# A change to a kernel

A Trainium2 kernel in raw Bass for eight cores. Each change is traced through the code before it is run; then its result is given, and at the end why.

## The inputs

From the reference program:

~~~python
D_MODEL = 1024
BATCH = 8
SEQ = 2048
DEPTH = 2
DEC_BATCH = 128
DEC_SEQ = 1
PAST_LEN = 16384
PAGE_SIZE = 128
N_META = 16
N_MIXERS = 2
N_POOL_LAYERS = (DEPTH + 1) // 2
N_RET_LAYERS = DEPTH // 2
POOL_WINDOWS = (2, 4, 8, 16)
POOL_GROUPS = len(POOL_WINDOWS)
POOL_GROUP_DIM = D_MODEL // POOL_GROUPS
POOL_BUF = max(POOL_WINDOWS) - 1
RET_HEADS = 4
RET_KDIM = D_MODEL // RET_HEADS
RET_VDIM = 2 * D_MODEL // RET_HEADS
RET_CHUNK = 128
ROPE_BASE = 10000.0
D_FF_RAW = -(-8 * D_MODEL // 3)
D_FF = -(-D_FF_RAW // 256) * 256
EPS = 1e-6
kernel_name = 'pool_retention_hybrid_step'
def setup_inputs(seed: int = 0) -> dict:
    key = jax.random.key(seed)
    ks = jax.random.split(key, 18)
    f32 = jnp.float32
    nrm = lambda k, shape, s: jax.random.normal(k, shape, f32) * s
    return {
        'x_prompt': nrm(ks[0], (BATCH, SEQ, D_MODEL), 1.0),
        'x_sample': nrm(ks[1], (DEC_BATCH, DEC_SEQ, D_MODEL), 1.0),
        'state_pool': nrm(ks[2], (N_POOL_LAYERS, DEC_BATCH, POOL_BUF, D_MODEL), 1.0),
        'state_ret': nrm(ks[3], (N_RET_LAYERS, DEC_BATCH, RET_HEADS, RET_KDIM, RET_VDIM), 0.1),
        'meta_tokens': nrm(ks[4], (N_META, D_MODEL), 1.0),
        'norm_mix': 1.0 + nrm(ks[5], (DEPTH, D_MODEL), 0.02),
        'norm_ffn': 1.0 + nrm(ks[6], (DEPTH, D_MODEL), 0.02),
        'norm_final': 1.0 + nrm(ks[7], (D_MODEL,), 0.02),
        'w_pool': nrm(ks[8], (N_POOL_LAYERS, POOL_GROUPS, POOL_GROUP_DIM, POOL_GROUP_DIM), POOL_GROUP_DIM ** -0.5),
        'pool_scale': 1.0 + nrm(ks[9], (N_POOL_LAYERS, D_MODEL), 0.02),
        'w_ret_in': nrm(ks[10], (N_RET_LAYERS, D_MODEL, 6 * D_MODEL), D_MODEL ** -0.5),
        'ret_gn_w': 1.0 + nrm(ks[11], (N_RET_LAYERS, 2 * D_MODEL), 0.02),
        'ret_gn_b': nrm(ks[12], (N_RET_LAYERS, 2 * D_MODEL), 0.02),
        'w_ret_out': nrm(ks[13], (N_RET_LAYERS, 2 * D_MODEL, D_MODEL), (2 * D_MODEL) ** -0.5),
        'w_ffn_gate': nrm(ks[14], (DEPTH, D_MODEL, D_FF), D_MODEL ** -0.5),
        'w_ffn_up': nrm(ks[15], (DEPTH, D_MODEL, D_FF), D_MODEL ** -0.5),
        'w_ffn_down': nrm(ks[16], (DEPTH, D_FF, D_MODEL), D_FF ** -0.5),
    }
~~~

## The kernel

This version passes the check below. Parts that the changes do not touch are left out, as marked.

~~~python
import contextlib
import ml_dtypes
import numpy as np
import concourse.bass as bass
import concourse.mybir as mybir
from concourse.bass_utils import run_bass_kernel_spmd
F32 = mybir.dt.float32
BF16 = mybir.dt.bfloat16
ACT = mybir.ActivationFunctionType
ALU = mybir.AluOpType
ENGS = ('pe', 'act', 'dve', 'pool', 'sp')
NCORES = 8
EPS = 1e-6
WINS = (2, 4, 8, 16)
class Op:
    __slots__ = ('eng', 'fn', 'deps', 'signal', 'sem', 'sigval', 'is_dma', 'idx', 'gidx', 'known', 'waits', 'rawdeps', 't')
    def __init__(self, eng, fn):
        self.eng = eng
        self.fn = fn
        self.deps = set()
        self.rawdeps = set()
        self.signal = False
        self.sem = None
# ... lines 24 to 36 left out
    dims.sort(key=lambda d: -d[0])
# ... lines 38 to 47 left out
class Prog:
    def __init__(self, nc, stack, quad_tensors=()):
# ... lines 50 to 53 left out
        self.sems = {e: stack.enter_context(nc.semaphore("s_" + e)) for e in ENGS if e != 'sp'}
# ... lines 55 to 59 left out
        self.free = {e: 0.0 for e in ENGS}
        self.dma_free = {'sp': 0.0, 'pool': 0.0}
    def _keys(self, ap):
        if isinstance(ap, str):
            return [(ap, 0, 1)]
        name = ap.tensor.name
        iv = _intervals(ap)
        if name in self.psum:
            return [((name, b), 0, 1) for b in sorted({x // 2048 for lo, hi in iv for x in (lo, hi - 1)})]
        if name in self.quad:
            row = ap.ap[0][0]
            p0 = ap.offset // row
            return [((name, q), lo, hi) for q in range(p0 // 32, (p0 + ap.ap[0][1] - 1) // 32 + 1) for lo, hi in iv]
        return [(name, lo, hi) for lo, hi in iv]
    def _touch(self, key, lo, hi, op, write):
        segs = self.segs.get(key)
        if segs is None:
# ... lines 77 to 112 left out
        self.segs[key] = out
    def _touch_psum(self, key, op, write):
        st = self.segs.get(key)
        if st is None:
# ... lines 117 to 129 left out
    def _mk(self, eng, fn, ins, outs, is_dma=False, cost=None, nbytes=0):
# ... lines 131 to 176 left out
        self.free[o.eng] = t + cost
        o.t = t + cost + late
    def op(self, eng, fn, ins=(), outs=(), cost=None):
        return self._mk(eng, fn, ins, outs, cost=cost)
    def dma(self, eng, pairs, ins=(), outs=(), sem=None, is_out=False, transpose=False):
        ent = self.dma_sems.get(sem)
        if ent is None:
            s = self.stack.enter_context(self.nc.semaphore("d%d" % len(self.dma_sems)))
            ent = self.dma_sems[sem] = [s, 0]
        s = ent[0]
        def fn(h, pairs=pairs, s=s):
            for (o_ap, i_ap) in pairs:
                (h.dma_start_transpose if transpose else h.dma_start)(out=o_ap, in_=i_ap).then_inc(s, 16)
            return None
        nbytes = sum(int(np.prod([d[1] for d in i_ap.ap])) * mybir.dt.size(i_ap.dtype) for _, i_ap in pairs)
        o = self._mk(eng, fn, ins, outs, is_dma=True, nbytes=nbytes)
        ent[1] += 16 * len(pairs)
        o.sem = s
        o.sigval = ent[1]
        if is_out:
            self.out_dmas.append(o)
        return o
    def finish(self):
        o = Op('sp', lambda h: None)
        o.deps = set(self.out_dmas)
        o.idx = len(self.ops['sp'])
        o.gidx = len(self.all)
        self.ops['sp'].append(o)
        self.all.append(o)
    def _resolve(self):
        cur = {e: {} for e in ENGS}
        for o in self.all:
            K = cur[o.eng]
            need = []
            for d in sorted(o.deps, key=lambda x: -x.gidx):
# ... lines 212 to 218 left out
                K = dict(K)
# ... lines 220 to 228 left out
    def emit(self):
# ... lines 230 to 238 left out
        def run(e, h):
            for o in self.ops[e]:
                best = {}
                for d in o.waits:
                    if best.get(id(d.sem), (0, None))[0] < d.sigval:
                        best[id(d.sem)] = (d.sigval, d.sem)
                for v, sem in best.values():
                    h.wait_ge(sem, v)
                ins = o.fn(h)
                if (not o.is_dma) and o.signal:
                    ins.then_inc(o.sem, 1)
        with nc.Block() as block:
            @block.tensor
            def _(h):
                run('pe', h)
            @block.scalar
            def _(h):
                run('act', h)
            @block.vector
            def _(h):
                run('dve', h)
            @block.gpsimd
            def _(h):
                run('pool', h)
            @block.sync
            def _(h):
                run('sp', h)
class Side:
    def __init__(self, prog):
        self.p = prog
        self.tasks = []
        self.busy = False
    def _when(self, x):
        if isinstance(x, Op):
            return x.t + 0.1
        if isinstance(x, tuple):
            return x[0].t - x[1]
        return self.p.free['pe'] + (x or 0.0)
    def add(self, gen, delay=0.0, front=False):
        ent = [self._when(delay), gen]
        if front:
            self.tasks.insert(0, ent)
        else:
            self.tasks.append(ent)
        return ent
    def poll(self):
        if self.busy:
            return
        self.busy = True
        for ent in list(self.tasks):
            if ent in self.tasks and ent[0] <= self.p.free['pe']:
                try:
                    ent[0] = self._when(next(ent[1]))
                except StopIteration:
                    self.tasks.remove(ent)
        self.busy = False
    def drain(self, ent):
        self.until(lambda: ent not in self.tasks)
    def until(self, cond):
        while not cond():
            nxt = min(e[0] for e in self.tasks)
            self.p.free['pe'] = max(self.p.free['pe'], nxt)
            self.poll()
NXA, NXB = 1056, 1040
TS = 128
OFF_S, OFF_M = 1024, 1040
C_NM0, C_NM1, C_NF0, C_NF1, C_NFIN, C_PS, C_GNW, C_GNB = 0, 8, 16, 24, 32, 40, 48, 64
C_VS, C_V8, C_GE, C_GES, C_NH, C_ID = 80, 112, 116, 148, 149, 157
C_D16 = NCF1 = C_ID + 128
C_AW = C_D16 + 256
C_BSP = C_AW + 128
NCF = C_BSP + 4 * 47
B_ID, B_ONE, B_CAU, B_BAND = 0, 128, 256, 384
B_SEAM = B_BAND + 4 * 143
NCB = B_SEAM + 4 * 15
def _gammas():
    return np.log(np.float32(1.0) - np.float32(2.0) ** (-5.0 - np.arange(4, dtype=np.float32))).astype(np.float32)
def _split(n, k):
    q, r = divmod(n, k)
    out, c = [], 0
    for i in range(k):
        w = q + (1 if i < r else 0)
        out.append((c, w))
        c += w
    return out
def build_program():
    nc = bass.Bass("TRN2", target_bir_lowering=False)
    def DI(name, shape):
        return nc.dram_tensor(name, list(shape), F32, kind="ExternalInput").ap()
    def DO(name, shape):
        return nc.dram_tensor(name, list(shape), F32, kind="ExternalOutput").ap()
    xTb = DI("xTb", [1024, 1024])
    xtok = DI("xtok", [2, 1024, 1024])
    xsp = DI("xsp", [2, 32, 1024])
    csd = DI("cs", [2, 128, NXA + 1024])
    cfd = DI("cf", [128, NCF])
    cbd = nc.dram_tensor("cb", [128, NCB], BF16, kind="ExternalInput").ap()
    gbd = DI("gb", [32, 1024])
    sp_prev = DI("sp_prev", [240, 1024])
# ... lines 338 to 352 left out
    sscr = nc.dram_tensor("sscr", [4, 128, 1024], F32, kind="Internal").ap()
    c_gu = nc.dram_tensor("c_gu", [2, 22, 128, 2048], BF16, kind="Internal").ap()
    c_d = nc.dram_tensor("c_d", [2, 2, 8, 128, 1408], BF16, kind="Internal").ap()
    vscr = nc.dram_tensor("vscr", [16, 4, 512], BF16, kind="Internal").ap()
# ... lines 357 to 359 left out
    with st:
        P = Prog(nc, st)
        sd = Side(P)
        def SB(name, shape, dt):
            return st.enter_context(nc.sbuf_tensor(name, list(shape), dt))
        def PS(name, shape):
            P.psum.add(name)
            return st.enter_context(nc.psum_tensor(name, list(shape), F32))
        hA = SB("hA", [128, 8, NXA], F32)
        hB = SB("hB", [128, 8, NXB], F32)
        xn = SB("xn", [128, 8, NXA], BF16)
        NW = 7
        W = [SB("w%d" % i, [128, 2048], BF16) for i in range(NW)]
        cs = SB("cs_sb", [128, 2, NXA], F32)
        U = SB("U", [128, 22592], BF16)
        FB = [SB("fb%d" % i, [128, 1024], F32) for i in range(3)]
# ... lines 376 to 388 left out
        on = [onT[:, i, :] for i in range(3)]
# ... lines 390 to 392 left out
        cf = SB("cf_sb", [128, NCF], F32)
        cb = SB("cb_sb", [128, NCB], BF16)
# ... lines 395 to 403 left out
        causal = cb[:, B_CAU:B_CAU + 128]
        def uview(off, k, n):
            return U[:, off:off + k * n].rearrange("p (k n) -> p k n", k=k)
        Q = [uview(0, 2, NXA), uview(2112, 2, NXA)]
        K = uview(4224, 2, NXA)
        G = [uview(10496, 4, NXB), uview(6336, 4, NXB)]
        V = uview(14656, 9, 512)
        PMt = uview(19264, 8, 128)
        KD = uview(20288, 9, 256)
        def kd(hf, h, t, k=1):
            if hf == 0 or h % 2 == 0:
                return KD[:, t:t + k, :]
            return (snb, snb2)[t // 4][:].rearrange("p a (b d) -> p (a b) d", d=256)[:, t % 4:t % 4 + k, :]
        HID = uview(10496, 11, NXA)
        PX = U[:, 0:2048].bitcast(F32)
        XNT = [U[:, 2048 + i * 1024:3072 + i * 1024] for i in range(5)]
        hBf = hB[:].rearrange("p k n -> p (k n)")
        WPF = hBf[:, 0:2048]
        WPS = hBf[:, 2048:3072].bitcast(BF16)
        PRV = hBf[:, 3072:5120].rearrange("p (k n) -> p k n", k=2)
        XT = [FB[0][:], FB[1][:], FB[2][:], U[:, 20480:22528].bitcast(F32), hBf[:, 5120:6144], hBf[:, 6144:7168],
              cs[:, 0, 0:1024], cs[:, 1, 0:1024]]
        XNA = [U[:, i * 1024:(i + 1) * 1024] for i in range(8)]
        XSA = U[:, 8192:10240].bitcast(F32)
        XRAW = U[:, 16384:18432].bitcast(F32)
        XGB = U[:, 18432:20480].bitcast(F32)
        XSB = snb2[:].rearrange("p a b -> p (a b)")
        DFA = [[on[0], on[1]], [snb[:, 0, :], snb[:, 1, :]]]
        XSN = U[:, 7168:9216].bitcast(F32)
        DF = uview(9216, 2, 512)
        SQB = uview(0, 8, 1024)
        def mm(out, lhsT, rhs, start, stop, skip=False, cost=None):
            n = rhs.free_size() * (4 if rhs.dtype == F32 else 1)
            return P.op('pe', lambda h: h.matmul(out, lhsT=lhsT, rhs=rhs, start=start, stop=stop, skip_group_check=skip),
                        ins=[lhsT, rhs], outs=[out], cost=max(n, 128) / 2400.0 + 0.003 if cost is None else cost)
        def xpose(out, in_, idn, start):
            return P.op('pe', lambda h: h.matmul(out, lhsT=in_, rhs=idn, start=start, stop=False, is_transpose=True,
                                                 skip_group_check=True), ins=[in_, idn], outs=[out], cost=0.06)
        def tr(out, in_, idn):
            return P.op('pe', lambda h: h.transpose(out, in_, idn), ins=[in_, idn], outs=[out], cost=0.056)
        def act(out, in_, func, scale=1.0, bias=None, accum=None):
            ins = [in_] + [a for a in (scale, bias) if a is not None and not isinstance(a, float)]
            kw = {}
            if bias is not None:
                kw['bias'] = bias
            if accum is not None:
                kw['accum_out'] = accum
            return P.op('act', lambda h: h.activation(out=out, in_=in_, func=func, scale=scale, **kw), ins=ins,
                        outs=[out] + ([accum] if accum is not None else []))
        def acopy(out, in_):
            return P.op('act', lambda h: h.copy(out=out, in_=in_), ins=[in_], outs=[out])
        def tt(out, a, b, op, eng='dve'):
            return P.op(eng, lambda h: h.tensor_tensor(out=out, in0=a, in1=b, op=op), ins=[a, b], outs=[out])
        def ts(out, a, s1, s2, op0, op1, eng='dve'):
            ins = [a] + [s for s in (s1, s2) if s is not None and not isinstance(s, float)]
            return P.op(eng, lambda h: h.tensor_scalar(out=out, in0=a, scalar1=s1, scalar2=s2, op0=op0, op1=op1),
                        ins=ins, outs=[out])
        def stto(out, a, s, b, op0, op1):
            ins = [a, b] + ([] if isinstance(s, float) else [s])
            return P.op('dve', lambda h: h.scalar_tensor_tensor(out=out, in0=a, scalar=s, in1=b, op0=op0, op1=op1),
                        ins=ins, outs=[out])
        def copy(out, in_, eng):
            return P.op(eng, lambda h: h.tensor_copy(out=out, in_=in_), ins=[in_], outs=[out])
        def load(out, in_, sem, eng='sp', ins=()):
            return P.dma(eng, [(out, in_)], ins=list(ins), outs=[out], sem=sem)
        def xpose_dma(out, in_, sem):
            return P.dma('sp', [(out, in_)], ins=[in_], outs=[out], sem=sem, transpose=True)
        def store(out, in_, sem, eng='sp', outs=()):
            return P.dma(eng, [(out, in_)], ins=[in_], outs=list(outs), sem=sem, is_out=True)
        ring = {'b': psM, 'i': 0}
        held = []
        def room(k):
            while sum(b not in held for b in ring['b']) < k:
                yield 0.3
        taken = {}
        def idle_since(b):
            k = P._keys(b[:])[0][0]
            st = P.segs.get(k)
            assert st is None or st[0].eng != 'pe' or not st[1]
            return max(st[0].t if st else 0.0, P.free['pe']), taken.get(k, 0)
        def bank(hold=False):
            sd.poll()
            b = min((x for x in ring['b'] if x not in held), key=idle_since)
            ring['i'] += 1
            taken[P._keys(b[:])[0][0]] = ring['i']
            if hold:
                held.append(b)
            return b
        VG = (3,)
        wl = []
        wkeep, wkept, wcast = {}, {}, []
        NCAST = 24
        def plan_ffn(l, first):
            for i in range(38):
                fh, k = divmod(i, 19)
                src = w_gu[l, fh * 11 + k] if k < 11 else w_d[l, fh, k - 11]
                kept = c_gu[l, fh * 11 + k] if k < 11 else c_d[l, fh, k - 11]
                key = 'wc%d_%d' % (l, i)
                if l == 0 and i > 4 and first:
                    wkeep[len(wl)] = (kept, key)
                elif l == 0 and i > 4 or l == 1 and i < NCAST:
                    wkept[len(wl)] = key
                    if first:
                        wcast.append((src, kept, key))
                    src = kept
                wl.append(src)
        def plan_ret():
            for h in range(4):
                wl.append(w_qk[h, 0])
                wl.append(w_qk[h, 1])
                for w in (w_v, w_g) if h in VG else (w_g, w_v):
                    wl.append(w[h, 0])
                    wl.append(w[h, 1])
                for i in range(2):
                    for k in ((2, 3) if h == 3 else (h - 1,) if h else ()):
                        wl.append(w_o[k, i])
# ... lines 520 to 527 left out
        def cast_gen(pace):
            t0 = P.free['pe']
            for i, (src, dst, key) in enumerate(wcast):
                n = src.shape[-1]
                b = hBf[:, 1024 * (i % 8):1024 * (i % 8) + 1024].bitcast(BF16)[:, 0:n]
                yield P.dma('pool', [(b, src)], outs=[b], sem=('wa', i % 8))
                P.dma('sp', [(dst, b)], ins=[b], outs=[key], sem=('wb', i % 8))
                made.add(key)
                yield max(0.0, t0 + pace * (i + 1) - P.free['pe'])
            copy(hB[:, :, 1024:1040], hA[:, :, 1024:1040], 'pool')
            xload(hB, xTb, 0, 512, 0)
            xload(hB, xTb, 512, 512, 1)
        wst = {'issued': 0, 'cur': 0, 'free': list(range(NW)), 'slot': {}}
        def wpump(most=1 << 30):
            while wst['free'] and wst['issued'] < min(len(wl), most):
                j = wst['issued']
                s = wst['free'].pop(0)
                wst['slot'][j] = s
                n = wl[j].shape[-1]
                assert j not in wkept or wkept[j] in made
                P.dma('pool', [(W[s][:, 0:n], wl[j])], ins=[wkept[j]] if j in wkept else [], outs=[W[s][:, 0:n]], sem=('w', s))
                wst['issued'] += 1
        def wget():
            wpump()
            j = wst['cur']
            assert j in wst['slot'], j
            wst['cur'] += 1
            if j in wkeep:
                dst, key = wkeep[j]
                made.add(key)
                src = W[wst['slot'][j]][:, 0:dst.shape[-1]]
                P.dma('sp', [(dst, src)], ins=[src], outs=[key], sem=('wc', wst['slot'][j]))
            return j, W[wst['slot'][j]]
        def wfree(j):
            wst['free'].append(wst['slot'][j])
            wpump()
        P.op('pool', lambda h: h.memset(rs4[0][:], 1.0), outs=[rs4[0][:]])
        P.op('pool', lambda h: h.tensor_tensor(out=rs4[0][:], in0=rs4[0][:], in1=rs4[0][:], op=ALU.pow), ins=[rs4[0][:]], outs=[rs4[0][:]])
        load(XT[0], xtok[0, 0:128, :], ('px', 0))
        load(cf[:, 0:NCF1], cfd[:, 0:NCF1], 'cf')
        load(XT[1], xtok[0, 128:256, :], ('px', 1))
        load(XRAW[0:32, :], xsp[0], 'xraw')
        load(cb[:], cbd[:, :], 'cb')
        load(XT[2], xtok[0, 256:384, :], ('px', 2))
        for g in range(4):
            load(WPF[:, g * 512:g * 512 + 512], wpool_d[:, g * 512:g * 512 + 512], ('wpf', g))
        for i in range(3, 8):
            load(XT[i], xtok[0, i * 128:(i + 1) * 128, :], ('px', i))
        load(cf[:, NCF1:NCF], cfd[:, NCF1:NCF], 'cf2')
        load(PRV[:, 0, :], sp_prev[0:128, :], 'prv0')
        load(PRV[0:112, 1, :], sp_prev[128:240, :], 'prv1')
        load(XGB[0:32, :], gbd[:, :], 'xgb')
        sqlast = [None]
        def square(h, sq, m, c0, n):
            sqlast[0] = act(sq[:, m, c0:c0 + n], h[:, m, c0:c0 + n], ACT.Square)
            return sqlast[0]
        nrm = {'i': 0}
        def rsq(dst, src, eps, n, k, eng='dve'):
            ts(dst, src, eps, None, ALU.add, ALU.bypass, eng)
            return P.op('pool', lambda h: h.tensor_tensor(out=dst, in0=dst, in1=cf[0:n, C_NH:C_NH + k], op=ALU.pow),
                        ins=[dst, cf[0:n, C_NH:C_NH + k]], outs=[dst], cost=0.4 + 0.18 * k)
        xpend = []
        handoff = []
        def xn_norm(h, sq, wcol, c0, n, **kw):
            xpend.append((c0, c0 + n, sd.add(norm_gen(h, sq, wcol, c0, n, after=sqlast[0], **kw), front=True)))
            handoff.append(xpend[-1])
        def need(c0, n):
            for e in list(xpend):
                if e[0] < c0 + n and e[1] > c0:
                    sd.drain(e[2])
                    xpend.remove(e)
                    if e in handoff:
                        handoff.remove(e)
        def norm_stat(r, sq, c0, n):
            pb = bank()
            tl = [(o, min(128, n - o)) for o in range(0, n, 128)]
            for i, (o, w) in enumerate(tl):
                for c in range(8):
                    mm(pb[0:w, i:i + 1], sq[:, c, c0 + o:c0 + o + w], onesb[:, 0:1], c == 0, c == 7)
            return rsq(r[:, 0:len(tl)], pb[:, 0:len(tl)], 1024.0 * EPS, 128, len(tl))
        def norm_gen(h, sq, wcol, c0, n, after=None, final=None, stat=None, pause=None):
# ... lines 609 to 631 left out
            held.remove(pb)
        def rstat(src, n, junk, k):
            q = ssq[k % 9]
            act(junk, src, ACT.Square, accum=q[0:n, 0:1])
            return q[0:n, 1:2], rsq(q[0:n, 1:2], q[0:n, 0:1], 1024.0 * EPS, n, 1, 'pool')
        PSB = U[:, 10240:12288].bitcast(F32)
        def scale_bc():
            for i in range(2):
                pb = bank()
                for c in range(4):
                    col = cf[:, C_PS + 4 * i + c:C_PS + 4 * i + c + 1]
                    tr(pb[:, c * 128:(c + 1) * 128], col.to_broadcast([128, 128]), cf[:, C_ID:C_ID + 128])
                copy(PSB[:, i * 512:(i + 1) * 512], pb[:], 'dve')
        def scale_wpool(g):
            o = g * 512
            tt(WPS[:, o:o + 512].rearrange("p (k n) -> p k n", k=2), WPF[:, o:o + 512].rearrange("p (k n) -> p k n", k=2),
               PSB[:, g * 256:(g + 1) * 256].unsqueeze(1).to_broadcast([128, 2, 256]), ALU.mult, 'pool')
        def stat_a(i):
            if i == 8:
                r = rstat(XRAW[0:32, :], 32, XSB[0:32, :], 8)[0]
                def scale():
                    ts(XSA[0:32, :], XRAW[0:32, :], r, 32.0, ALU.mult, ALU.mult)
                    copy(XSB[0:32, :], XSA[0:32, :], 'dve')
            else:
                r = rstat(XT[i], 128, XNA[i], i)[0]
                def scale():
                    ts(XNA[i], XT[i], r, 32.0, ALU.mult, ALU.mult, 'dve' if i < 3 else 'pool')
            return scale
        def pool_a(s0, T, special, ahead, pumps=()):
            wp = WPS[:].rearrange("p (g k n) -> p g k n", g=4, k=2)
            n = 128 * T
            nt = n + (32 if special else 0)
            c0 = s0 * 128
            def front(g):
                bd = B_BAND + g * 143
                DF = DFA[g % 2]
                for j in range(2):
                    c = 2 * g + j
                    pd = bank(True)
                    cc = slice(c * 128, (c + 1) * 128)
                    for s in range(T):
                        w = min(143, n - 128 * s)
                        mm(pd[:, 128 * s:128 * s + w], XNA[s0 + s][:, cc], cb[:, bd:bd + w], s == 0, False, skip=True)
                    if s0 == 0:
                        mm(pd[:, 0:15], XSB[0:32, cc], cb[0:32, B_SEAM + g * 15:B_SEAM + g * 15 + 15], False, True, skip=True)
                    else:
                        mm(pd[:, 0:15], XNA[s0 - 1][96:128, cc], cb[96:128, bd + 128:bd + 143], False, True, skip=True)
                    gcol = cf[:, C_NM0 + c:C_NM0 + c + 1]
                    if special:
                        bs = C_BSP + g * 47
                        pp = bank()
                        mm(pp[:, 0:32], XSA[0:32, cc], cf[0:32, bs:bs + 32], True, False, skip=True)
                        for kc, kn in ((0, 128), (1, 112)):
                            off = C_AW + (kc * 4 + g) * 16
                            mm(pp[:, 32:48], PRV[0:kn, kc, cc], cf[0:kn, off:off + 16], False, kc == 1, skip=True)
                        acopy(pvs[:, j, :], pp[:, 32:48])
                        stto(DF[j][:, n:n + 16], pp[:, 0:16], gcol, pvs[:, j, :], ALU.mult, ALU.add)
                        ts(DF[j][:, n + 16:n + 32], pp[:, 16:32], gcol, None, ALU.mult, ALU.bypass)
                    x = act(DF[j][:, 0:n], pd[:, 0:n], ACT.Copy, scale=gcol)
                    held.remove(pd)
                pbs = []
                for m in range(2):
                    cm = 2 * g + m
                    cc = slice(cm * 128, (cm + 1) * 128)
                    pb = bank(True)
                    pbs.append(pb)
                    for s in range(T):
                        xpose(pb[:, 128 * s:128 * s + 128], XT[s0 + s][:, cc], cf[:, C_ID:C_ID + 128], s == 0)
                    if special:
                        xpose(pb[:, n:n + 32], XRAW[0:32, cc], cf[0:32, C_ID:C_ID + 32], False)
                return pbs, x
            def back(g, pbs):
                for m in range(2):
                    cm = 2 * g + m
                    pb = pbs[m]
                    for k in range(2):
                        mm(pb[:, 0:nt], wp[:, g, k, m * 128:(m + 1) * 128], DFA[g % 2][k][:, 0:nt], False, k == 1, skip=True)
                    copy(hA[:, cm, c0:c0 + nt], pb[:, 0:nt], 'dve')
                    held.remove(pb)
                for m in range(2):
                    cm = 2 * g + m
                    hs = hA[:, cm, c0:c0 + nt]
                    sqlast[0] = square(hA, xn, cm, c0, nt) if m == 0 and g != 1 else tt(xn[:, cm, c0:c0 + nt], hs, hs, ALU.mult)
            yield from room(4)
            nxt, x = front(0)
            late = []
            for g in range(4):
                cur = nxt
                yield x
                if g < 3:
                    yield from room(4)
                    nxt, x = front(g + 1)
                back(g, cur)
                if g == 3:
                    break
                for f in late:
                    f()
                late = [stat_a(i) for i in ahead[g:g + 1]]
                if g < len(pumps):
                    wpump(pumps[g])
            ng = norm_gen(hA, xn, C_NF0, c0, nt)
# ... lines 733 to 741 left out
        def pool_gen(h, xts, wtile):
# ... lines 743 to 749 left out
            def ld(i):
                if i < 8 and i not in loaded:
                    b = xi[0] % nx
                    xi[0] += 1
                    loaded[i] = (b, load(xts[b], xtok[1, i * 128:(i + 1) * 128, :], ('px', b)))
# ... lines 755 to 760 left out
            for blk in range(2):
# ... lines 762 to 771 left out
                for g in range(4):
                    bd = B_BAND + g * 143
                    for j in range(2):
                        c = 2 * g + j
                        pd = bank()
                        cc = slice(c * 128, (c + 1) * 128)
                        for s in range(4):
                            n = min(143, 512 - 128 * s)
                            mm(pd[:, 128 * s:128 * s + n], XNT[(4 * blk + s) % 5][:, cc], cb[:, bd:bd + n], s == 0, False, skip=True)
                        if blk == 0:
                            mm(pd[:, 0:15], XSN[0:32, cc], cf[0:32, C_BSP + g * 47 + 32:C_BSP + g * 47 + 47], False, True, skip=True)
                        else:
                            mm(pd[:, 0:15], XNT[3][96:128, cc], cb[96:128, bd + 128:bd + 143], False, True, skip=True)
                        x = act(DF[:, j, :], pd[:], ACT.Copy, scale=cf[:, C_NM0 + c:C_NM0 + c + 1])
                    yield x
                    for m in range(2):
# ... lines 788 to 801 left out
            yield 3.0
        def hadd(h, m, c0, n, pb):
            tt(h[:, m, c0:c0 + n], pb[:, 0:n], h[:, m, c0:c0 + n], ALU.add)
        sgi = [0]
        def ffn(h, blocks, exit_fn, sq, entry=3, xm=4, at_down=None, mid=None, tail=None):
            mid = mid or blocks
            tail = tail or blocks
            def gate_up(wt, ci, c0, n):
                wv = wt[:].rearrange("p (k n) -> p k n", k=8)
                need(c0, n)
                pg = bank(True)
                for k in range(8):
                    mm(pg[:, 0:n], wv[:, k, 0:128], xn[:, k, c0:c0 + n], k == 0, k == 7)
                pu = bank()
                for k in range(8):
                    mm(pu[:, 0:n], wv[:, k, 128:256], xn[:, k, c0:c0 + n], k == 0, k == 7)
                sg = sgv[sgi[0] % 4][:, 0:n]
                sgi[0] += 1
                act(sg, pg[:, 0:n], ACT.Silu)
                held.remove(pg)
                tt(HID[:, ci, c0:c0 + n], pu[:, 0:n], sg, ALU.mult)
                sd.poll()
            def down(wt, m, c0, n, last):
                wv = wt[:, 0:1408].rearrange("p (k n) -> p k n", k=11)
                pb = bank()
                for k in range(11):
                    mm(pb[:, 0:n], wv[:, k, :], HID[:, k, c0:c0 + n], k == 0, k == 10)
                hadd(h, m, c0, n, pb)
                if last:
                    square(h, sq, m, c0, n)
                sd.poll()
            for fh in range(2):
                j = 0
                while j < 11:
# ... lines 836 to 838 left out
                    for bi, (c0, n) in enumerate(bl):
                        for i, (wj, wt) in enumerate(tl):
                            gate_up(wt, j + i, c0, n)
                            if bi == len(bl) - 1:
                                wfree(wj)
                    j += ne
                last = fh == 1
                if last and at_down is not None:
                    at_down()
                m = 0
# ... lines 849 to 866 left out
        def gn_stats(po, n, eps_ap):
            s = stt[stx[0] % 3]
            stx[0] += 1
            P.op('dve', lambda h: h.bn_stats(out=s[0:n, 0:6], in_=po), ins=[po], outs=[s[0:n, 0:6]], cost=0.7)
            P.op('dve', lambda h: h.bn_aggr(out=s[0:n, 6:8], in_=s[0:n, 0:6]), ins=[s[0:n, 0:6]], outs=[s[0:n, 6:8]])
            rsq(s[0:n, 8:9], s[0:n, 7:8], eps_ap, n, 1)
            x = ts(s[0:n, 9:10], s[0:n, 6:7], s[0:n, 8:9], -1.0, ALU.mult, ALU.mult, 'pool')
            return s, x
        def gate_gen(po, n, h, eps_ap, gdst, gsrc, after=None, guard=None, freed=None):
# ... lines 876 to 981 left out
        def qk_proj(hf, h, blocks, outer):
            wk = wget()
            wq = wget()
            def one(wt, dst, c0, n):
                wv = wt[:].rearrange("p (k n) -> p k n", k=8)
                need(c0, n)
# ... lines 988 to 1069 left out
        def g_one(wt, h, i, m, c0, n):
            wv = wt[:].rearrange("p (k n) -> p k n", k=8)
            pb = bank()
            for k in range(8):
                mm(pb[:, 0:n], wv[:, k, m * 128:(m + 1) * 128], xn[:, k, c0:c0 + n], k == 0, k == 7)
            act(G[h % 2][:, 2 * i + m, c0:c0 + n], pb[:, 0:n], ACT.Silu)
            if i == 1 and m == 1:
                gdone[h] = c0 + n
            sd.poll()
        def g_proj(hf, h, blocks):
            for i in range(2):
                wj, wt = wget()
                for m in range(2):
                    for c0, n in blocks:
                        g_one(wt, h, i, m, c0, n)
                wfree(wj)
            if hf == 0:
                copy(gS[:, h, :, :], G[h % 2][:, :, 1024:1040], 'pool')
# ... lines 1088 to 1130 left out
            def past(x, d):
                return P.free['pe'] > x.t + d
# ... lines 1133 to 1156 left out
            def v_load(b, p):
                if b < nb1[0]:
                    src = vscr[b:b + 1, 2 * p:2 * p + 2, :].rearrange("o a b -> o (a b)").to_broadcast([128, 1024])
                    loads['v', b, p] = load(vA[p], src, ('vb', p), ins=['vscr%d' % h for h in (2 * p, 2 * p + 1)])
                elif b < 16 and p == 1:
                    src = vscr[b:b + 1, :, :].rearrange("o a b -> o (a b)").to_broadcast([128, 2048])
                    loads['v', b, 0] = loads['v', b, 1] = load(vB[b % 2], src, ('vb', b % 2), ins=['vscr%d' % h for h in range(4)])
# ... lines 1164 to 1171 left out
            def rows(b, q, sn, x):
                while not past(x, 1.5):
                    yield 0.2
                for c in range(2):
                    for hd in range(4):
                        mm(psU[32 * hd:32 * hd + 16, :], q[:, 2 * hd + c, :], sn[hd][:, 512 * c:512 * c + 512], False,
                           b == 15 and c == 1, skip=True)
                out[0] = b + 1
# ... lines 1180 to 1229 left out
            def col(o):
                return cf[:, o:o + 16].rearrange("p (h e) -> p e h", h=4).unsqueeze(3).to_broadcast([128, 4, 4, 16])
# ... lines 1232 to 1238 left out
        def free_a():
            return len(samp['fin']) == 3 and not any(e in sd.tasks for e in samp['fin'])
# ... lines 1241 to 1268 left out
        GAPS = (2.5, 2.5, 2.5, 1.0)
        def xload(h, xT, c0, n, k, eng='sp'):
            load(h[:, :, c0:c0 + n], xT.rearrange("(k p) n -> p k n", p=128)[:, :, c0:c0 + n], ('x', k), eng)
        FA0 = _split(NXA, 3)
# ... lines 1273 to 1275 left out
        def run_all(gen):
            for _ in gen:
                pass
        FA = [(0, 384), (384, 384), (768, 288)]
# ... lines 1280 to 1286 left out
        wpump(2)
        run_all(pool_a(0, 3, False, (3, 4, 5), (3, 4)))
        def pool_rest():
            ents = []
            for (c0, n), a in zip(FA[1:], ((3, 3, False, (6, 7)), (6, 2, True, ()))):
                def g(a=a, prev=list(ents)):
                    while any(e in sd.tasks for e in prev):
                        yield 0.3
                    yield from pool_a(*a)
                ents.append(sd.add(g()))
                xpend.append((c0, c0 + n, ents[-1]))
        pool_rest()
        def exitN(h, wcol):
            def f(bi, c0, n):
                xn_norm(h, xn, wcol, c0, n)
            return f
        ffn(hA, FA, exitN(hA, C_NM1), xn, entry=5, at_down=lambda: ring.update(b=psM + [psU]))
        load(cs[:], csd[:, :, 0:NXA].rearrange("c p n -> p c n"), 'cs')
        P.dma('sp', [(nps_prev[:, :, :], sp_prev.rearrange("(b j) d -> b j d", j=15)[:, 1:15, :])], sem='npsprev', is_out=True)
# ... lines 1306 to 1310 left out
        def stat_b():
            while pent in sd.tasks:
                yield 0.5
            for i, (c0, n) in enumerate(F512):
                for m in range(8):
                    x = act(SQB[:, m, c0:c0 + n], hB[:, m, c0:c0 + n], ACT.Square)
                    yield 1.0
                yield x
                yield norm_stat(rsB[:, i, :], SQB, c0, n)
        bent = sd.add(stat_b())
        def nB():
            sd.drain(bent)
            for i, (c0, n) in enumerate(F512):
                xpend.append((c0, c0 + n, sd.add(norm_gen(hB, None, C_NF0, c0, n, stat=rsB[:, i, :]))))
        def exitA(bi, c0, n):
            samp['fin'].append(sd.add(norm_gen(hA, SQB, C_NFIN, c0, n, after=sqlast[0], final=(yTa, 'ya'), pause=5.0)))
        ffn(hA, A3, exitA, SQB, at_down=nB, mid=F512)
        def cs_b():
            while len(stored) < 48:
                yield 0.5
            for c in range(2):
                load(cs[:, c, 0:1024], csd[c, :, NXA:NXA + 1024], ('cs', c))
                yield 0.5
        csent = sd.add(cs_b(), delay=170.0)
        ffn(hB, F512, exitN(hB, C_NM1), xn, tail=A3)
        sd.drain(csent)
        ret(1, hB, A3, _split(1024, 2), B3, exitN(hB, C_NF1))
        def exitB(bi, c0, n):
            sd.add(norm_gen(hB, xn, C_NFIN, c0, n, after=sqlast[0], final=(yTb, 'yb')), front=True)
        ffn(hB, B3, exitB, xn)
# ... lines 1341 to 1346 left out
def _const_tables():
    lg = _gammas().astype(np.float64)
    cf = np.zeros((128, NCF), np.float32)
    cb = np.zeros((128, NCB), np.float32)
# ... lines 1351 to 1361 left out
    for g, w in enumerate(WINS):
        for r in range(240):
            b, jj = divmod(r, 15)
            if jj >= 16 - w:
                cf[r % 128, C_AW + ((r // 128) * 4 + g) * 16 + b] = 1.0 / w
        s = np.arange(128)[:, None]
        t = np.arange(143)[None, :]
        cb[:, B_BAND + g * 143:B_BAND + (g + 1) * 143] = np.where((t >= s) & (t < s + w), 1.0 / w, 0.0) - (t == s)
        o = C_BSP + g * 47
        cf[0:16, o:o + 16] = np.eye(16) * (1.0 / w - 1.0)
        s = np.arange(16)[:, None]
        t = np.arange(16)[None, :]
        cf[16:32, o + 16:o + 32] = np.where((t >= s) & (t < s + w), 1.0 / np.minimum(t + 1, w), 0.0) - (t == s)
        t = np.arange(15)[None, :]
        cf[16:32, o + 32:o + 47] = np.where(t + 16 - s < w, 1.0 / w, 0.0)
        cb[16:32, B_SEAM + g * 15:B_SEAM + (g + 1) * 15] = np.where(t + 16 - s < w, 1.0 / w, 0.0)
        cb[:, B_ID:B_ID + 128] = np.eye(128)
    cb[:, B_ONE:B_ONE + 128] = 1.0
    cb[:, B_CAU:B_CAU + 128] = (j[None, :] >= j[:, None])
    theta = (1.0 / (np.float32(10000.0) ** np.linspace(0.0, 1.0, 128, dtype=np.float32))).astype(np.float32)
    pos = np.concatenate([np.arange(16, 1040), np.full(16, 16384), np.arange(0, 16), np.arange(1040, 2064)]).astype(np.float32)
# ... lines 1383 to 1385 left out
def _vec8(v):
    return np.ascontiguousarray(v.reshape(-1, 128).T)
def _pm(a):
    lead, kk, n = a.shape[:-2], a.shape[-2] // 128, a.shape[-1]
    return np.ascontiguousarray(a.reshape(*lead, kk, 128, n).swapaxes(-3, -2).reshape(*lead, 128, kk * n))
_CACHE = {}
def kernel(x_prompt, x_sample, state_pool, state_ret, meta_tokens, norm_mix, norm_ffn, norm_final,
           w_pool, pool_scale, w_ret_in, ret_gn_w, ret_gn_b, w_ret_out, w_ffn_gate, w_ffn_up, w_ffn_down):
    f = lambda a: np.asarray(a, dtype=np.float32)
    x_prompt, x_sample, state_pool, state_ret, meta_tokens = map(f, (x_prompt, x_sample, state_pool, state_ret, meta_tokens))
# ... lines 1396 to 1412 left out
    def halves(a):
        return np.concatenate([a[:, 0::2], a[:, 1::2]], axis=1)
# ... lines 1415 to 1422 left out
    for b in range(NCORES):
        xp = x_prompt[b]
        xs_ = x_sample[b * 16:(b + 1) * 16, 0, :]
        in_maps.append(dict(shared, **{
            "xTb": np.ascontiguousarray(xp[1024:2048].T),
            "xtok": np.ascontiguousarray(xp.reshape(2, 1024, 1024)),
            "xsp": np.ascontiguousarray(np.stack([np.concatenate([xs_, meta_tokens]), np.concatenate([xp[2032:2048], xp[1008:1024]])])),
            "sp_prev": np.ascontiguousarray(state_pool[0, b * 16:(b + 1) * 16].reshape(240, 1024)),
            "sret": np.ascontiguousarray(state_ret[0, b * 16:(b + 1) * 16].reshape(16, 4, 128, 1024)),
        }))
    res = run_bass_kernel_spmd(nc, in_maps, core_ids=list(range(NCORES)))
    R = res.results
# ... lines 1435 to 1452 left out
~~~

## The check

Each version is built for the chip and then run in the instruction-level simulator with its race detector on. The run must end, and the outputs must be finite and agree with the reference within bounds. A version can fail by a data race, a semaphore race, a deadlock, NaN or inf, wrong values, a read of memory that it has not written, or a refusal by the build. The simulator fills memory that was never written with NaN and refuses most reads of bytes that still belong to an earlier tile. The race detector takes semaphore waits and drains, with what follows from them, as order. Queue order serves between TensorE's matmuls and transposes, except in the row-tile case below; on another engine it does not order a compute instruction's write after an earlier compute instruction's read, whatever the distance. It also counts as data races, when nothing orders them, two engines on one PSUM bank and 32-partition quadrant, reads included; two matmuls from different row tiles of one tiling mode into one bank and quadrant; and two Pool instructions in which different Q7 cores both read or both write the same 16 partitions, the cores being counted from each operand's start partition. A wait on an engine's compute instruction covers its earlier compute instructions. Most reads of SBUF or PSUM bytes last written under another tensor's name are refused, padding included.

## Change 1, to the kernel above

~~~diff
--- before.py
+++ after.py
@@ -305,12 +305,13 @@
 C_NM0, C_NM1, C_NF0, C_NF1, C_NFIN, C_PS, C_GNW, C_GNB = 0, 8, 16, 24, 32, 40, 48, 64
 C_VS, C_V8, C_GE, C_GES, C_NH, C_ID = 80, 112, 116, 148, 149, 157
 C_D16 = NCF1 = C_ID + 128
-C_AW = C_D16 + 256
-C_BSP = C_AW + 128
-NCF = C_BSP + 4 * 47
+C_BSP = C_D16 + 256
+NCF = C_BSP + 4 * 15
 B_ID, B_ONE, B_CAU, B_BAND = 0, 128, 256, 384
 B_SEAM = B_BAND + 4 * 143
-NCB = B_SEAM + 4 * 15
+B_SP3 = B_SEAM + 4 * 15
+B_AW = B_SP3 + 4 * 32
+NCB = B_AW + 8 * 16
 def _gammas():
     return np.log(np.float32(1.0) - np.float32(2.0) ** (-5.0 - np.arange(4, dtype=np.float32))).astype(np.float32)
 def _split(n, k):
@@ -327,6 +328,7 @@
         return nc.dram_tensor(name, list(shape), F32, kind="ExternalInput").ap()
     def DO(name, shape):
         return nc.dram_tensor(name, list(shape), F32, kind="ExternalOutput").ap()
+    xTa = DI("xTa", [1024, NXA])
     xTb = DI("xTb", [1024, 1024])
     xtok = DI("xtok", [2, 1024, 1024])
     xsp = DI("xsp", [2, 32, 1024])
@@ -428,6 +430,7 @@
         XRAW = U[:, 16384:18432].bitcast(F32)
         XGB = U[:, 18432:20480].bitcast(F32)
         XSB = snb2[:].rearrange("p a b -> p (a b)")
+        PRH = hBf[:, 0:2048].bitcast(BF16).rearrange("p (i k n) -> p i k n", i=2, k=2)
         DFA = [[on[0], on[1]], [snb[:, 0, :], snb[:, 1, :]]]
         XSN = U[:, 7168:9216].bitcast(F32)
         DF = uview(9216, 2, 512)
@@ -499,9 +502,9 @@
                 src = w_gu[l, fh * 11 + k] if k < 11 else w_d[l, fh, k - 11]
                 kept = c_gu[l, fh * 11 + k] if k < 11 else c_d[l, fh, k - 11]
                 key = 'wc%d_%d' % (l, i)
-                if l == 0 and i > 4 and first:
+                if l == 0 and first:
                     wkeep[len(wl)] = (kept, key)
-                elif l == 0 and i > 4 or l == 1 and i < NCAST:
+                elif l == 0 or l == 1 and i < NCAST:
                     wkept[len(wl)] = key
                     if first:
                         wcast.append((src, kept, key))
@@ -538,8 +541,9 @@
             xload(hB, xTb, 0, 512, 0)
             xload(hB, xTb, 512, 512, 1)
         wst = {'issued': 0, 'cur': 0, 'free': list(range(NW)), 'slot': {}}
+        wcap = [5]
         def wpump(most=1 << 30):
-            while wst['free'] and wst['issued'] < min(len(wl), most):
+            while wst['free'] and wst['issued'] < min(len(wl), most, wcap[0]):
                 j = wst['issued']
                 s = wst['free'].pop(0)
                 wst['slot'][j] = s
@@ -552,12 +556,15 @@
             j = wst['cur']
             assert j in wst['slot'], j
             wst['cur'] += 1
+            if j > 4:
+                wback(j)
+            return j, W[wst['slot'][j]]
+        def wback(j, ins=()):
             if j in wkeep:
                 dst, key = wkeep[j]
                 made.add(key)
                 src = W[wst['slot'][j]][:, 0:dst.shape[-1]]
-                P.dma('sp', [(dst, src)], ins=[src], outs=[key], sem=('wc', wst['slot'][j]))
-            return j, W[wst['slot'][j]]
+                P.dma('sp', [(dst, src)], ins=[src] + list(ins), outs=[key], sem=('wc', wst['slot'][j]))
         def wfree(j):
             wst['free'].append(wst['slot'][j])
             wpump()
@@ -571,12 +578,11 @@
         load(XT[2], xtok[0, 256:384, :], ('px', 2))
         for g in range(4):
             load(WPF[:, g * 512:g * 512 + 512], wpool_d[:, g * 512:g * 512 + 512], ('wpf', g))
-        for i in range(3, 8):
+        def hload(c0, n, i):
+            load(hA[:, :, c0:c0 + n], xTa.rearrange("(k p) n -> p k n", p=128)[:, :, c0:c0 + n], ('hx', i))
+        for i in range(3, 6):
             load(XT[i], xtok[0, i * 128:(i + 1) * 128, :], ('px', i))
-        load(cf[:, NCF1:NCF], cfd[:, NCF1:NCF], 'cf2')
-        load(PRV[:, 0, :], sp_prev[0:128, :], 'prv0')
-        load(PRV[0:112, 1, :], sp_prev[128:240, :], 'prv1')
-        load(XGB[0:32, :], gbd[:, :], 'xgb')
+        hload(384, 384, 0)
         sqlast = [None]
         def square(h, sq, m, c0, n):
             sqlast[0] = act(sq[:, m, c0:c0 + n], h[:, m, c0:c0 + n], ACT.Square)
@@ -657,7 +663,33 @@
                 def scale():
                     ts(XNA[i], XT[i], r, 32.0, ALU.mult, ALU.mult, 'dve' if i < 3 else 'pool')
             return scale
-        def pool_a(s0, T, special, ahead, pumps=()):
+        lates = []
+        def late_loads():
+            for i in range(6, 8):
+                lates.append(load(XT[i], xtok[0, i * 128:(i + 1) * 128, :], ('px', i), ins=[hA[:, 1, 384:768]]))
+            lates.append(load(PRV[:, 0, :], sp_prev[0:128, :], 'prv0'))
+            lates.append(load(PRV[0:112, 1, :], sp_prev[128:240, :], 'prv1'))
+            hload(768, 288, 1)
+            load(cf[:, NCF1:NCF], cfd[:, NCF1:NCF], 'cf2')
+            load(XGB[0:32, :], gbd[:, :], 'xgb')
+            wcap[0] = 1 << 30
+        def split_prev():
+            tt(XSB[32:64, :], XSA[0:32, :], XSB[0:32, :], ALU.subtract, 'pool')
+            copy(XSB[64:96, :], XSB[0:32, :], 'pool')
+            while not lates:
+                yield 0.3
+            f = []
+            for i in (6, 7):
+                yield lates[i - 6]
+                f.append(stat_a(i))
+            for x in f:
+                yield 0.8
+                x()
+            for k, kn in ((0, 128), (1, 112)):
+                yield lates[2 + k]
+                yield acopy(PRH[0:kn, 0, k, :], PRV[0:kn, k, :])
+                tt(PRH[0:kn, 1, k, :], PRV[0:kn, k, :], PRH[0:kn, 0, k, :], ALU.subtract, 'pool')
+        def pool_a(s0, T, special, ahead, pumps=(), hook=None):
             wp = WPS[:].rearrange("p (g k n) -> p g k n", g=4, k=2)
             n = 128 * T
             nt = n + (32 if special else 0)
@@ -678,36 +710,37 @@
                         mm(pd[:, 0:15], XNA[s0 - 1][96:128, cc], cb[96:128, bd + 128:bd + 143], False, True, skip=True)
                     gcol = cf[:, C_NM0 + c:C_NM0 + c + 1]
                     if special:
-                        bs = C_BSP + g * 47
                         pp = bank()
-                        mm(pp[:, 0:32], XSA[0:32, cc], cf[0:32, bs:bs + 32], True, False, skip=True)
+                        mm(pp[:, 0:32], XSB[0:96, cc], cb[0:96, B_SP3 + g * 32:B_SP3 + g * 32 + 32], True, False, skip=True)
                         for kc, kn in ((0, 128), (1, 112)):
-                            off = C_AW + (kc * 4 + g) * 16
-                            mm(pp[:, 32:48], PRV[0:kn, kc, cc], cf[0:kn, off:off + 16], False, kc == 1, skip=True)
+                            off = B_AW + (kc * 4 + g) * 16
+                            for i in range(2):
+                                mm(pp[:, 32:48], PRH[0:kn, i, kc, cc], cb[0:kn, off:off + 16], False, kc == 1 and i == 1, skip=True)
                         acopy(pvs[:, j, :], pp[:, 32:48])
                         stto(DF[j][:, n:n + 16], pp[:, 0:16], gcol, pvs[:, j, :], ALU.mult, ALU.add)
                         ts(DF[j][:, n + 16:n + 32], pp[:, 16:32], gcol, None, ALU.mult, ALU.bypass)
                     x = act(DF[j][:, 0:n], pd[:, 0:n], ACT.Copy, scale=gcol)
                     held.remove(pd)
                 pbs = []
-                for m in range(2):
+                for m in range(2 if s0 == 0 else 0):
                     cm = 2 * g + m
                     cc = slice(cm * 128, (cm + 1) * 128)
                     pb = bank(True)
                     pbs.append(pb)
                     for s in range(T):
                         xpose(pb[:, 128 * s:128 * s + 128], XT[s0 + s][:, cc], cf[:, C_ID:C_ID + 128], s == 0)
-                    if special:
-                        xpose(pb[:, n:n + 32], XRAW[0:32, cc], cf[0:32, C_ID:C_ID + 32], False)
                 return pbs, x
             def back(g, pbs):
                 for m in range(2):
                     cm = 2 * g + m
-                    pb = pbs[m]
+                    pb = pbs[m] if pbs else bank()
                     for k in range(2):
-                        mm(pb[:, 0:nt], wp[:, g, k, m * 128:(m + 1) * 128], DFA[g % 2][k][:, 0:nt], False, k == 1, skip=True)
-                    copy(hA[:, cm, c0:c0 + nt], pb[:, 0:nt], 'dve')
-                    held.remove(pb)
+                        mm(pb[:, 0:nt], wp[:, g, k, m * 128:(m + 1) * 128], DFA[g % 2][k][:, 0:nt], s0 > 0 and k == 0, k == 1, skip=True)
+                    if pbs:
+                        copy(hA[:, cm, c0:c0 + nt], pb[:, 0:nt], 'dve')
+                        held.remove(pb)
+                    else:
+                        hadd(hA, cm, c0, nt, pb)
                 for m in range(2):
                     cm = 2 * g + m
                     hs = hA[:, cm, c0:c0 + nt]
@@ -722,6 +755,8 @@
                     yield from room(4)
                     nxt, x = front(g + 1)
                 back(g, cur)
+                if hook is not None and g == 0:
+                    hook()
                 if g == 3:
                     break
                 for f in late:
@@ -779,7 +814,7 @@
                             n = min(143, 512 - 128 * s)
                             mm(pd[:, 128 * s:128 * s + n], XNT[(4 * blk + s) % 5][:, cc], cb[:, bd:bd + n], s == 0, False, skip=True)
                         if blk == 0:
-                            mm(pd[:, 0:15], XSN[0:32, cc], cf[0:32, C_BSP + g * 47 + 32:C_BSP + g * 47 + 47], False, True, skip=True)
+                            mm(pd[:, 0:15], XSN[0:32, cc], cf[0:32, C_BSP + g * 15:C_BSP + g * 15 + 15], False, True, skip=True)
                         else:
                             mm(pd[:, 0:15], XNT[3][96:128, cc], cb[96:128, bd + 128:bd + 143], False, True, skip=True)
                         x = act(DF[:, j, :], pd[:], ACT.Copy, scale=cf[:, C_NM0 + c:C_NM0 + c + 1])
@@ -839,6 +874,8 @@
                     for bi, (c0, n) in enumerate(bl):
                         for i, (wj, wt) in enumerate(tl):
                             gate_up(wt, j + i, c0, n)
+                            if bi == 1 and wj < 5:
+                                wback(wj, [xn[:, 7, c0:c0 + n]])
                             if bi == len(bl) - 1:
                                 wfree(wj)
                     j += ne
@@ -1288,8 +1325,10 @@
         run_all(pool_a(0, 3, False, (3, 4, 5), (3, 4)))
         def pool_rest():
             ents = []
-            for (c0, n), a in zip(FA[1:], ((3, 3, False, (6, 7)), (6, 2, True, ()))):
+            for (c0, n), a in zip(FA[1:], ((3, 3, False, (), (), late_loads), (6, 2, True, ()))):
                 def g(a=a, prev=list(ents)):
+                    if a[2]:
+                        yield from split_prev()
                     while any(e in sd.tasks for e in prev):
                         yield 0.3
                     yield from pool_a(*a)
@@ -1363,17 +1402,21 @@
         for r in range(240):
             b, jj = divmod(r, 15)
             if jj >= 16 - w:
-                cf[r % 128, C_AW + ((r // 128) * 4 + g) * 16 + b] = 1.0 / w
+                cb[r % 128, B_AW + ((r // 128) * 4 + g) * 16 + b] = 1.0 / w
         s = np.arange(128)[:, None]
         t = np.arange(143)[None, :]
         cb[:, B_BAND + g * 143:B_BAND + (g + 1) * 143] = np.where((t >= s) & (t < s + w), 1.0 / w, 0.0) - (t == s)
-        o = C_BSP + g * 47
-        cf[0:16, o:o + 16] = np.eye(16) * (1.0 / w - 1.0)
+        c = np.zeros((32, 32), np.float32)
+        c[0:16, 0:16] = np.eye(16) * (1.0 / w - 1.0)
         s = np.arange(16)[:, None]
         t = np.arange(16)[None, :]
-        cf[16:32, o + 16:o + 32] = np.where((t >= s) & (t < s + w), 1.0 / np.minimum(t + 1, w), 0.0) - (t == s)
+        c[16:32, 16:32] = np.where((t >= s) & (t < s + w), 1.0 / np.minimum(t + 1, w), 0.0) - (t == s)
+        hi = c.astype(ml_dtypes.bfloat16).astype(np.float32)
+        o = B_SP3 + g * 32
+        cb[0:32, o:o + 32] = cb[32:64, o:o + 32] = hi
+        cb[64:96, o:o + 32] = c - hi
         t = np.arange(15)[None, :]
-        cf[16:32, o + 32:o + 47] = np.where(t + 16 - s < w, 1.0 / w, 0.0)
+        cf[16:32, C_BSP + g * 15:C_BSP + (g + 1) * 15] = np.where(t + 16 - s < w, 1.0 / w, 0.0)
         cb[16:32, B_SEAM + g * 15:B_SEAM + (g + 1) * 15] = np.where(t + 16 - s < w, 1.0 / w, 0.0)
         cb[:, B_ID:B_ID + 128] = np.eye(128)
     cb[:, B_ONE:B_ONE + 128] = 1.0
@@ -1424,6 +1467,7 @@
         xp = x_prompt[b]
         xs_ = x_sample[b * 16:(b + 1) * 16, 0, :]
         in_maps.append(dict(shared, **{
+            "xTa": np.ascontiguousarray(np.concatenate([xp[0:1024], xs_, meta_tokens]).T),
             "xTb": np.ascontiguousarray(xp[1024:2048].T),
             "xtok": np.ascontiguousarray(xp.reshape(2, 1024, 1024)),
             "xsp": np.ascontiguousarray(np.stack([np.concatenate([xs_, meta_tokens]), np.concatenate([xp[2032:2048], xp[1008:1024]])])),
~~~

### Trace

1. Hunks in order.
- Constants: `C_AW` leaves `cf`; `C_BSP` has 15 columns per group; `cb` gains `B_SP3` (128 columns) and `B_AW` (128).
- New input `xTa` [1024, 1056].
- New view `PRH` on `hBf[:, 0:2048]` as bf16, over the bytes of `WPF`.
- `plan_ffn`: layer-0 weights 0..4 are now kept in `c_gu` and re-read.
- `wcap = [5]` caps `wpump`; `wback` is split out of `wget`.
- Prologue: XT 6 and 7, `cf2`, `PRV`, `XGB` loads move out; `hload(384, 384, 0)` is added.
- `late_loads`, `split_prev` added: Pool and ScalarE writes to `XSB[32:96]` and `PRH`.
- `front`: special matmuls go to bf16; transposes only for `s0 == 0`.
- `back`: for `s0 > 0` a fresh bank, start flag, `hadd`.
- `hook` after `back(0)`; `pool_gen` offset; `wback` in `ffn`; `pool_rest` wiring; tables; host `xTa`.

2. Partly left out and not guessed at: `_intervals`, `_mk`, `_touch`, `_touch_psum`, `_resolve`, `emit`, `ffn`, `pool_a`, `norm_gen`, lines 376-388 and 1280-1286.

3. Offsets. `C_D16 = 285`, `C_BSP = 541`, `NCF = 601`; group 3 reads 586..601. `B_SEAM = 956`, `B_SP3 = 1016`, `B_AW = 1144`, `NCB = 1272`; the last block is 1144 + 7*16 = 1256..1272. SBUF: `cf` shrinks 256*4 bytes, `cb` grows 256*2 bytes. Writers and readers use the same formulas.

4. Arithmetic. Rows 0:32 give hi(x)·hi(c), rows 32:64 give lo(x)·hi(c), rows 64:96 give hi(x)·(c − hi). Only lo·lo is dropped. `1/w` is exact in bf16 for w = 2, 4, 8, 16, so `PRH` hi plus lo reproduces the old sum. The start flag on `pp[:, 0:32]` clears the bank's bits on all four quadrants, so the first matmul into 32:48 overwrites and three accumulate. In `back`, `s0 > 0 and k == 0` starts each fresh bank. `hadd` adds to `hA`, whose columns 384:768 and 768:1056 hold `xTa`: tokens, then samples at 1024, meta at 1040, the order `XRAW` had. Values agree.

5. Does the cap starve `wget`? `wpump(2)`, then pumps 3 and 4, then `wget` pumps to 5. With `entry=5` weights 0..4 are taken first. Block 1 calls `need(384, 384)`, which drains the task whose hook sets `wcap[0] = 1 << 30`; later `wfree` and `wget` pump freely. The assertion `j in wst['slot']` holds for j = 5.

6. Is `wback` done once, before the slot is reused? For `wj < 5` it runs at `bi == 1`, before `wfree` at `bi == 2`. It lists `src` in `ins`, so the refill of `W[s]` depends on it. `made.add(key)` happens here, long before the second layer-0 pass. `('wc', slot)` is used again only by the weight that refills that slot, whose load waited on the earlier store: one DMA in flight per semaphore.

7. Semaphores `('px', 6)`, `('px', 7)`, `prv0`, `prv1`, `('hx', 0/1)`, `cf2`, `xgb` each keep one DMA here. Their issue, but for the new `('hx', 0/1)`, moves later on SP. `ins=[hA[:, 1, 384:768]]` makes SP wait on the `hadd` of `back(0)`, which needs only earlier loads: no cycle.

8. Emission order of the late readers. `split_prev` spins on `while not lates`; `late_loads` fills `lates` with no yield inside, so all four entries exist. `stat_a(6)`, `stat_a(7)` follow their loads, and `pool_a(6, ...)` follows both scales and the `PRH` writes through `yield from`. Its `hadd` on 768:1056 comes after `hload(768, 288, 1)`. One open point: a reader of `cf[:, 285:]` or `XGB` in lines 1280-1286 or 733-741 would now precede its load; no printed line has one before `pool_gen` and the sampling code.

9. Is `XSB[0:32]` written before `split_prev` reads it? `pool_a(0, ...)` already read `XSB[0:32, cc]` in its seam matmul, so `stat_a(8)`'s scale was emitted earlier, which also wrote `XSA`. `XSB[0:96]` is complete before the K = 96 matmul. `PRH` overwrites `WPF` under the same name `hB`; the reads in `scale_wpool` precede `back`, and the overlap is tracked by range. `PRH[0:112, i, 1]` is read only on 112 rows, all written. `cast_gen` on `hBf` comes later as before.

10. Legality of `tt(XSB[32:64, :], XSA[0:32, :], XSB[0:32, :], ALU.subtract, 'pool')`. Operands are SBUF, both inputs start at partition 0, the output at 32. The Trainium skill, "VectorE: DVE Perf Modes", states that the back end compares the start partitions of the SBUF inputs; these match. On a Pool output shifted by a quadrant, the Trainium skill does not say. A refusal stays possible but is not shown.

11. Row tiles in `pp`. The K = 96 matmul, and those with K = 128 and 112, all start at partition 0, so they share row position 0. The removed K = 32 matmul had the same position. No second row tile enters the bank.

12. Pool neighbours of the new instructions, with cores counted from each operand's start partition.
- The `tt` reads `XSB[0:32]` and `XSA[0:32]` with cores 0, 1; the `copy` reads `XSB[0:32]` with cores 0, 1. Same cores.
- The `tt` writes partitions 32..63 through cores 0 and 1; the `copy` writes 64..95 through cores 0 and 1.
- Any full-height Pool write puts cores 2, 3 on partitions 32..63 and cores 4, 5 on 64..95. Such writes surround these two: `rsq(..., 128, 1, 'pool')` in `stat_a(5)`, `ts(XNA[i], ..., 'pool')` for i = 3..5, the `rsq` of `norm_stat`, then `stat_a(6)` and `stat_a(7)` inside `split_prev`.

13. Does a wait separate them? `_keys` builds dependences from tensor name and byte range, and `Prog(nc, st)` passes no `quad_tensors`. The `tt` depends on the DVE writer of `XSB[0:32]` and `XSA`, and on the seam matmuls that read the range. These stem from `stat_a(8)` and `pool_a(0)`'s fronts; the scales of tiles 4 and 5 on Pool feed only `pool_a(3)`, so no wait of the `tt` covers them. The `copy` shares the `snb2` range with the `tt` and may wait on it, which covers earlier Pool work for the `copy` but not for the `tt`. Afterwards `rsq` on `ssq[6]` touches other tensors and waits on ScalarE's `Square`, which follows a DMA; the `copy` is not in that chain by any printed line. The Trainium skill, "GPSIMD Engine Reference", states that consecutive Pool instructions are no barrier between cores. The check counts two Pool instructions in which different cores write the same 16 partitions as a race. That rule is worded by partitions, not bytes, and both sides of this pair meet it.

14. The `PRH` subtracts start at partition 0 on all operands, so cores match every full-height neighbour; their input from `acopy` is tracked.

15. Weighing. Values, bounds, PSUM flags, DMA semaphores and weight handling close. The fault met first should be the shifted Pool write `XSB[32:64]`, and then `XSB[64:96]`, unordered against full-height Pool writes on those partitions, on every schedule. A build refusal of the shifted operand ranks below as merely possible, and a pass would need the detector to require overlapping bytes. The forecast is a data race.

Verdict before the run: it fails with a data race (chance of passing: 36 in 100).

### Result

The version failed with a data race.

~~~text
RaceCondition: Serialization hazard (Pool instruction with Q7 core 2 writing SBUF partitions 32-47 then Pool instruction with Q7 core 0 writing SBUF partitions 32-47): the earlier instruction is Pool instruction #32 and engine Pool is only synchronized with Pool instructions through #30 when the current instruction issues; two Q7 cores both reading, or both writing, the same 16 SBUF partitions at the same time can corrupt data and hang the Pool engine (seen on trn2 hardware). Make the Pool engine wait for the earlier instruction's completion before it issues the current one.
Earlier instruction:
I-16781 :  PL TensorScalarPtr out=[dt.bfloat16@U_set+5120:[[22592, 128], [1, 1024]]] in=[dt.float32@hB_set+6144:[[8320, 128], [1, 1024]], dt.float32@ssq5_set+1:[[2, 128], [1, 1]], 32] op0=AluOpType.mult reverse0=False op1=AluOpType.mult reverse1=False apply_transpose=False is_tensor_scalar_addr=False is_scalar_tensor_tensor=False is_tensor_tensor_scan=False negate_second_output=False  update:S[s_pool]++1
Current instruction:
I-16783 :  PL TensorTensor out=[dt.bfloat16@snb2_set+32768:[[1024, 32], [1, 1024]]] in=[dt.float32@U_set+4096:[[11296, 32], [1, 1024]], dt.bfloat16@snb2_set:[[1024, 32], [1, 1024]]] op=AluOpType.subtract  update:S[s_pool]++1
~~~

## Trying a fix

Steps 12 and 13 found it: instruction #32 is the scale of `XNA[5]` (U+5120), core 2 on partitions 32-47; the current one is the `XSB[32:64]` subtract, core 0 there, synchronized only through #30. Both shifted writes, the `XSB[64:96]` copy included, must leave Pool; VectorE has no such cores.

~~~diff
--- before.py
+++ after.py
@@ -675,6 +675,6 @@
             wcap[0] = 1 << 30
         def split_prev():
-            tt(XSB[32:64, :], XSA[0:32, :], XSB[0:32, :], ALU.subtract, 'pool')
-            copy(XSB[64:96, :], XSB[0:32, :], 'pool')
+            tt(XSB[32:64, :], XSA[0:32, :], XSB[0:32, :], ALU.subtract)
+            copy(XSB[64:96, :], XSB[0:32, :], 'dve')
             while not lates:
                 yield 0.3
~~~

The remaining printed Pool work of this stage starts at partition 0, so its cores agree. Both subtract inputs start in quadrant 0, and the K = 96 matmul's dependence on the later VectorE copy covers the subtract too. The values stay the same. Remaining risks are a build objection to the shifted VectorE output, and a fault hidden behind the first, such as a left-out early reader of `XGB` or `cf[:, NCF1:]`. These weigh less than the evidence for a pass. Chance of passing: 77 in 100.

The patched version passed the check.

The run confirms that with both shifted writes on VectorE the build, the race detector and the values hold in the simulator; the patched version was not run on a chip. The patch cures the fault: the unordered Pool pair is gone, not hidden. The try says that both writes "must leave Pool". That is too strict: the message asks only for a wait on the earlier Pool instruction before the current one issues. No run left the `copy` on Pool with the subtract moved, so the need to move the `copy` is not proven.

## Why change 1 failed

The rule comes from the message: two Pool instructions in which different Q7 cores both read, or both write, the same 16 partitions need a wait or an explicit drain between them, whatever the tensor. Here both write. `_keys` orders by tensor name and byte range, and so gives no such wait across `XNA[5]` and `XSB`. Before the change the printed Pool outputs started at partition 0, so the cores agreed. The message reports harm on trn2; this kernel was not run on a chip.

The trace in hindsight. The forecast was right. Steps 12 and 13 decided it: they named the shifted `tt` and the scale of tile 5. Step 13 says the scales of tiles 4 and 5 "feed only `pool_a(3)`". That is false: `XNA[s0 - 1]` with `s0 = 6` reads `XNA[5]` in `pool_a(6, ...)` too, emitted later, so the finding stands for tile 5. For tile 4, the finding that its scale is unordered before the `tt` is false: its scale comes before the two Pool instructions of `rsq` in `stat_a(5)`, so it is at most #29, and Pool was synchronized through #30. Step 4's "Only lo·lo is dropped" also leaves out that the low parts are rounded to bf16; the patched version shows the values within bounds. Steps 5, 9 and 13 rested on left-out lines (`ffn`, the call of `stat_a(8)`, `_mk`). The failing run settles step 10, since the build accepted the shifted operand, and step 15, since no byte overlap is needed. The patched version settles step 8's open point in the simulator. It also moves the `copy`, so the second fault that step 15 forecast, on `XSB[64:96]`, is neither shown nor ruled out.

To carry over. When a change adds a Pool instruction with an operand that starts at a partition other than 0, count cores from each operand's start and look for a wait against every Pool instruction in which another core reads, or writes, the same 16 partitions that the new one reads, or writes. A tracker keyed on tensor and byte range does not add such a wait for a pair in different tensors; only a wait made for another reason, or an explicit drain, can order them.
